# Reordered start-up of the hybrid layer: memory V before K, block 0 normalised by rows and transposed, earlier residual reload, new phase of the FFN raw-weight rotation

A Trainium2 kernel in Tile, reviewed for correctness before it was run.

## The reference

~~~python
import jax, jax.numpy as jnp
from jax import lax
import numpy as np
D_MODEL = 1024
BATCH = 1
SEQ = 1024
DEPTH = 1
N_MEM = 256
MIX_WIDTH = D_MODEL
POOL_WIDTH = MIX_WIDTH // 2
POOL_GROUPS = 4
POOL_GROUP_DIM = POOL_WIDTH // POOL_GROUPS
POOL_WINDOWS = (2, 4, 8, 16)
GLA_VALUE_WIDTH = MIX_WIDTH - POOL_WIDTH
GLA_KEY_WIDTH = GLA_VALUE_WIDTH // 2
GLA_HEADS = 4
GLA_DK = GLA_KEY_WIDTH // GLA_HEADS
GLA_DV = GLA_VALUE_WIDTH // GLA_HEADS
GLA_GATE_RANK = 16
GLA_GATE_NORMALIZER = 16.0
GLA_CHUNK = 64
OFF_Q = POOL_WIDTH
OFF_K = OFF_Q + GLA_KEY_WIDTH
OFF_V = OFF_K + GLA_KEY_WIDTH
OFF_G = OFF_V + GLA_VALUE_WIDTH
OFF_R = OFF_G + GLA_GATE_RANK
IN_PROJ_WIDTH = OFF_R + GLA_VALUE_WIDTH
XATTN_HEADS = 4
XATTN_HEAD_DIM = D_MODEL // XATTN_HEADS
D_FF = 2816
CONV_WIDTH = 3
EPS = 1e-6
kernel_name = 'hybrid_pool_gla_memxattn_convffn'
def rms_norm(x, w):
    x32 = x.astype(jnp.float32)
    y = x32 * lax.rsqrt(jnp.mean(x32 * x32, axis=-1, keepdims=True) + EPS)
    return (y * w.astype(jnp.float32)).astype(x.dtype)
def multiscale_pool(p, pool_w, pool_scale):
    b, s, _ = p.shape
    pg = p.reshape(b, s, POOL_GROUPS, POOL_GROUP_DIM)
    cs = jnp.cumsum(pg.astype(jnp.float32), axis=1)
    t = jnp.arange(s)
    pooled = []
    for g, w in enumerate(POOL_WINDOWS):
        c = cs[:, :, g]
        c_prev = jnp.pad(c, ((0, 0), (w, 0), (0, 0)))[:, :s]
        cnt = jnp.minimum(t + 1, w).astype(jnp.float32)[None, :, None]
        pooled.append((c - c_prev) / cnt)
    pooled = jnp.stack(pooled, axis=2).astype(p.dtype) - pg
    mixed = jnp.einsum('bsgc,gcd->bsgd', pooled, pool_w)
    return mixed.reshape(b, s, POOL_WIDTH) * pool_scale
def gla_chunked(q, k, v, log_g):
    b, h, s, dk = q.shape
    dv = v.shape[-1]
    nc = s // GLA_CHUNK
    f32 = jnp.float32
    q = q.astype(f32).reshape(b, h, nc, GLA_CHUNK, dk) * (dk ** -0.5)
    k = k.astype(f32).reshape(b, h, nc, GLA_CHUNK, dk)
    v = v.astype(f32).reshape(b, h, nc, GLA_CHUNK, dv)
    G = jnp.cumsum(log_g.astype(f32).reshape(b, h, nc, GLA_CHUNK, dk), axis=3)
    G_last = G[:, :, :, -1]
    q_dec = q * jnp.exp(G)
    k_dec = k * jnp.exp(-G)
    causal = jnp.tril(jnp.ones((GLA_CHUNK, GLA_CHUNK), dtype=bool))
    scores = jnp.where(causal, jnp.einsum('bhnid,bhnjd->bhnij', q_dec, k_dec), 0.0)
    o_intra = jnp.einsum('bhnij,bhnje->bhnie', scores, v)
    k_to_end = k * jnp.exp(G_last[:, :, :, None] - G)
    chunk_kv = jnp.einsum('bhnjd,bhnje->bhnde', k_to_end, v)
    decay = jnp.exp(G_last)
    def step(state, inp):
        dec, kv = inp
        return state * dec[..., None] + kv, state
    init = jnp.zeros((b, h, dk, dv), f32)
    _, prev_states = lax.scan(step, init, (jnp.moveaxis(decay, 2, 0), jnp.moveaxis(chunk_kv, 2, 0)))
    prev_states = jnp.moveaxis(prev_states, 0, 2)
    o_inter = jnp.einsum('bhnid,bhnde->bhnie', q_dec, prev_states)
    return (o_intra + o_inter).reshape(b, h, s, dv)
def hybrid_mixer(h, w_in, pool_w, pool_scale, gk_w2, gk_b, gla_norm_w, w_out):
    b, s, _ = h.shape
    proj = h @ w_in
    p = proj[..., :OFF_Q]
    q = proj[..., OFF_Q:OFF_K]
    k = proj[..., OFF_K:OFF_V]
    v = proj[..., OFF_V:OFF_G]
    g_low = proj[..., OFF_G:OFF_R]
    r = proj[..., OFF_R:]
    pool_out = multiscale_pool(p, pool_w, pool_scale)
    log_g = jax.nn.log_sigmoid((g_low @ gk_w2 + gk_b).astype(jnp.float32)) / GLA_GATE_NORMALIZER
    def heads(t, d):
        return t.reshape(b, s, GLA_HEADS, d).transpose(0, 2, 1, 3)
    o = gla_chunked(heads(q, GLA_DK), heads(k, GLA_DK), heads(v, GLA_DV), heads(log_g, GLA_DK))
    o = rms_norm(o, gla_norm_w).transpose(0, 2, 1, 3).reshape(b, s, GLA_VALUE_WIDTH).astype(h.dtype)
    gla_out = o * jax.nn.silu(r)
    return jnp.concatenate([pool_out, gla_out], axis=-1) @ w_out
def memory_cross_attention(h, mem_n, wq, wkv, wo):
    b, s, _ = h.shape
    m = mem_n.shape[1]
    q = (h @ wq).reshape(b, s, XATTN_HEADS, XATTN_HEAD_DIM)
    kv = mem_n @ wkv
    k = kv[..., :D_MODEL].reshape(b, m, XATTN_HEADS, XATTN_HEAD_DIM)
    v = kv[..., D_MODEL:].reshape(b, m, XATTN_HEADS, XATTN_HEAD_DIM)
    scores = jnp.einsum('bshd,bmhd->bhsm', q, k).astype(jnp.float32) * (XATTN_HEAD_DIM ** -0.5)
    probs = jax.nn.softmax(scores, axis=-1).astype(v.dtype)
    o = jnp.einsum('bhsm,bmhd->bshd', probs, v).reshape(b, s, D_MODEL)
    return o @ wo
def conv_ffn(h, w_up, conv_w, conv_b, w_down):
    s = h.shape[1]
    u = h @ w_up
    u_pad = jnp.pad(u, ((0, 0), (CONV_WIDTH - 1, 0), (0, 0)))
    u = conv_b + conv_w[0] * u_pad[:, 0:s] + conv_w[1] * u_pad[:, 1:1 + s] + conv_w[2] * u_pad[:, 2:2 + s]
    gate = u[..., :D_FF]
    val = u[..., D_FF:]
    return (jax.nn.silu(gate) * val) @ w_down
def setup_inputs(seed: int = 0) -> dict:
    key = jax.random.key(seed)
    ks = jax.random.split(key, 24)
    f32 = jnp.float32
    L = DEPTH
    def nrm(k, shape, scale):
        return jax.random.normal(k, shape, f32) * scale
    def gain(k, shape):
        return 1.0 + 0.05 * jax.random.normal(k, shape, f32)
    return {
        'x': jax.random.normal(ks[0], (BATCH, SEQ, D_MODEL), f32),
        'mem': jax.random.normal(ks[1], (BATCH, N_MEM, D_MODEL), f32),
        'norm_mix_w': gain(ks[2], (L, D_MODEL)),
        'w_in': nrm(ks[3], (L, D_MODEL, IN_PROJ_WIDTH), D_MODEL ** -0.5),
        'pool_w': nrm(ks[4], (L, POOL_GROUPS, POOL_GROUP_DIM, POOL_GROUP_DIM), POOL_GROUP_DIM ** -0.5),
        'pool_scale': 0.5 + 0.05 * jax.random.normal(ks[5], (L, POOL_WIDTH), f32),
        'gk_w2': nrm(ks[6], (L, GLA_GATE_RANK, GLA_KEY_WIDTH), GLA_GATE_RANK ** -0.5),
        'gk_b': nrm(ks[7], (L, GLA_KEY_WIDTH), 0.1),
        'gla_norm_w': gain(ks[8], (L, GLA_DV)),
        'w_out': nrm(ks[9], (L, MIX_WIDTH, D_MODEL), MIX_WIDTH ** -0.5),
        'norm_xattn_w': gain(ks[10], (L, D_MODEL)),
        'norm_mem_w': gain(ks[11], (L, D_MODEL)),
        'xattn_wq': nrm(ks[12], (L, D_MODEL, D_MODEL), D_MODEL ** -0.5),
        'xattn_wkv': nrm(ks[13], (L, D_MODEL, 2 * D_MODEL), D_MODEL ** -0.5),
        'xattn_wo': nrm(ks[14], (L, D_MODEL, D_MODEL), D_MODEL ** -0.5),
        'norm_ffn_w': gain(ks[15], (L, D_MODEL)),
        'ffn_w_up': nrm(ks[16], (L, D_MODEL, 2 * D_FF), D_MODEL ** -0.5),
        'ffn_conv_w': nrm(ks[17], (L, CONV_WIDTH, 2 * D_FF), CONV_WIDTH ** -0.5),
        'ffn_conv_b': nrm(ks[18], (L, 2 * D_FF), 0.01),
        'ffn_w_down': nrm(ks[19], (L, D_FF, D_MODEL), D_FF ** -0.5),
        'norm_final_w': gain(ks[20], (D_MODEL,)),
    }
def reference(x, mem, norm_mix_w, w_in, pool_w, pool_scale, gk_w2, gk_b, gla_norm_w, w_out,
              norm_xattn_w, norm_mem_w, xattn_wq, xattn_wkv, xattn_wo,
              norm_ffn_w, ffn_w_up, ffn_conv_w, ffn_conv_b, ffn_w_down, norm_final_w):
    for l in range(DEPTH):
        h = rms_norm(x, norm_mix_w[l])
        x = x + hybrid_mixer(h, w_in[l], pool_w[l], pool_scale[l], gk_w2[l], gk_b[l], gla_norm_w[l], w_out[l])
        h = rms_norm(x, norm_xattn_w[l])
        m = rms_norm(mem, norm_mem_w[l])
        x = x + memory_cross_attention(h, m, xattn_wq[l], xattn_wkv[l], xattn_wo[l])
        h = rms_norm(x, norm_ffn_w[l])
        x = x + conv_ffn(h, ffn_w_up[l], ffn_conv_w[l], ffn_conv_b[l], ffn_w_down[l])
    return rms_norm(x, norm_final_w)
_drawn_inputs = setup_inputs
def setup_inputs(seed=0):
    import zlib
    import numpy as np
    out = dict(_drawn_inputs(seed))
    spreads = {}
    factors = {'gk_b': 3.033,
     'norm_xattn_w': 8.0,
     'norm_mem_w': 7.453,
     'ffn_conv_b': 48.639,
     'norm_ffn_w': 8.0}
    for name, (base, spread) in spreads.items():
        noise = np.random.default_rng([zlib.crc32(name.encode()), seed]).standard_normal(out[name].shape)
        drawn = base * np.exp(spread * noise) if base else spread * noise
        out[name] = __import__('jax').numpy.asarray(drawn.astype(out[name].dtype))
    for name, factor in factors.items():
        out[name] = (out[name] * factor).astype(out[name].dtype)
    return out
~~~

## The kernel before

This version passed the check below.

Parts that the change does not touch are left out, as marked.

~~~python
from contextlib import ExitStack
import concourse.bass as bass
import concourse.tile as tile
from concourse import mybir
from concourse.masks import make_identity
from concourse._compat import with_exitstack
F32 = mybir.dt.float32
F32R = mybir.dt.float32r
AF = mybir.ActivationFunctionType
ALU = mybir.AluOpType
AX = mybir.AxisListType
PSUM = bass.MemoryType.PSUM
P = 128
T = 1024
D = 1024
KT = D // P
TB = 512
NB = T // TB
M = 256
DFF = 2816
NF = DFF // P
EPS = 1e-6
WINDOWS = (2, 4, 8, 16)
HALO = 16
HK = KT // 2
OFF_Q, OFF_K, OFF_V, OFF_R = 512, 768, 1024, 1552
class Pair:
    def __init__(self, hi, lo):
        self.hi, self.lo = hi, lo
    def __getitem__(self, idx):
        return Pair(self.hi[idx], self.lo[idx])
@with_exitstack
def hybrid_layer(ctx: ExitStack, tc: tile.TileContext, x, mem, w_in, pool_w, gk_w2, gk_b, w_out, norm_xattn_w,
                 wq, wkv, wo, norm_ffn_w, w_up, w_down, norm_final_w, xT, memT, vecs, out):
    nc = tc.nc
    const = ctx.enter_context(tc.tile_pool(name="const", bufs=1))
    big = ctx.enter_context(tc.tile_pool(name="big", bufs=40))
    wts = ctx.enter_context(tc.tile_pool(name="wts", bufs=4))
    tmp = ctx.enter_context(tc.tile_pool(name="tmp", bufs=6))
    small = ctx.enter_context(tc.tile_pool(name="small", bufs=8))
    first = ExitStack()
    mixc = first.enter_context(tc.tile_pool(name="mixc", bufs=1))
    psA = ctx.enter_context(tc.tile_pool(name="psA", bufs=5, space=PSUM))
    psB = ctx.enter_context(tc.tile_pool(name="psB", bufs=3, space=PSUM))
    pin = tc.keep_in_program_order
    uid = [0]
    turn = [0]
    def nm(s):
        uid[0] += 1
        return f"{s}{uid[0]}"
    def f4(*shape):
        return big.tile([P, *shape], F32, tag="big", name=nm("f"))
    def r4(*shape):
        return big.tile([P, *shape], F32R, tag="big", name=nm("r"))
    def t2(n=528):
        return tmp.tile([P, n], F32, tag="tmp", name=nm("t"))
    def sc(n):
        return small.tile([P, n], F32, tag="small", name=nm("s"))
    def bankA():
        return psA.tile([P, 512], F32, tag="psA", name=nm("pa"))
    def bankB():
        return psB.tile([P, 512], F32, tag="psB", name=nm("pb"))
    def bankU():
        turn[0] += 1
        return (bankA if turn[0] % 8 in (0, 1, 5, 6, 7) else bankB)()
# ... lines 66 to 76 left out
    def cols(src, c0):
        return chunk((src[:, c0:c0 + P].rearrange("(k p) c -> p k c", p=P), KT, P))
    def rows(src, k0, nk, c0, n, roomy=False):
        return chunk((src[k0 * P:(k0 + nk) * P, c0:c0 + n].rearrange("(k p) c -> p k c", p=P), nk, n), roomy)
    def wunit(src, a, b, roomy=False):
# ... lines 82 to 84 left out
        else:
            w = Pair(wts.tile([P, a, b], F32R, tag="whi", name=nm("wh")),
                     wts.tile([P, a, b], F32R, tag="wlo", name=nm("wl")))
# ... lines 88 to 93 left out
    def chunk(spec, lasting=False):
        src, a, b, roomy = *spec, early[0]
        raw = []
        def issue():
            if not raw:
                raw.append(f4(a, b) if roomy else wts.tile([P, a, b], F32, tag="wraw", bufs=2, name=nm("wr")))
                dma(raw[0], src)
        if roomy:
            issues.append(issue)
        def unit(half):
            issue()
            return wunit(raw[0][:, half * (a // 2):(half + 1) * (a // 2), :], a // 2, b, lasting)
        return [lambda: unit(0), lambda: unit(1)]
    early, issues = [False], []
    class Stream:
        AHEAD = 2
        def __init__(self):
            self.make, self.units, self.pos = [], [], 0
        def load(self, upto):
            while len(self.units) < min(upto, len(self.make)):
                self.units.append(self.make[len(self.units)]())
        def take(self, ahead=AHEAD):
            self.load(self.pos + 1 + ahead)
            w, self.units[self.pos] = self.units[self.pos], None
            self.pos += 1
            return w
    ws = Stream()
    starting, pinned = [True], [True]
    class Job:
        def __init__(self, specs, gen):
            self.specs, self.gen, self.done, self.open, self.limit = specs, gen, False, False, None
    plan = []
    def job(specs, gen):
        j = Job(specs, gen)
        for c in specs:
            ws.make.extend(c)
        plan.append(j)
        return j
    def step():
# ... lines 133 to 145 left out
        return 0.0
    def fill(us):
        while us > 0:
            c = step()
            if c is None:
                return
            us -= c
    def finish(j):
        while not j.done:
            plan[0].open, plan[0].limit = True, None
            step()
    def weave(chain):
        for us in chain:
            fill(us)
    def proj_feat(ps, h, n=TB):
        for k in range(KT):
            if k % 4 == 0:
                w = ws.take()
            mm3(ps, w[:, k % 4, :], h.k(k), k == 0, k == KT - 1)
            yield n * 3 / 2400
    def proj_tok(banks, feat, nk, step_k, n):
        for kc in range(0, nk, step_k // 2):
            w = ws.take()
            for i, ps in enumerate(banks):
                for kk in range(step_k // 2):
                    a = feat.k(kc + kk)
                    mm3(ps, a[:, i * P:(i + 1) * P], w[:, kk, :], kc + kk == 0, kc + kk == nk - 1)
                    yield n * 3 / 2400
    class Feat:
        def __init__(self, n, nk=KT):
            self.per = 1024 // n
            self.hi = [r4(self.per, n) for _ in range(nk // self.per)]
# ... lines 178 to 180 left out
        def slot(self, k):
            return Pair(self.hi[k // self.per], self.lo[k // self.per])
        def put(self, k0, nk, c0, n, src, scale=None):
            for j in range(0, nk, self.per):
                m = min(self.per, nk)
# ... lines 186 to 188 left out
    class Parts:
# ... lines 190 to 193 left out
        def slot(self, k):
            return self.parts[k // self.n].slot(k % self.n)
        def put(self, k0, nk, *a):
            self.parts[k0 // self.n].put(k0 % self.n, nk, *a)
    ident = const.tile([P, P], F32, name="ident")
    make_identity(nc, ident)
    halfneg = const.tile([P, 4], F32, name="halfneg")
    nc.gpsimd.memset(halfneg, -0.5)
    def dma(dst, src):
        ins = nc.sync.dma_start(out=dst, in_=src)
        if starting or pinned:
            pin(ins)
    def bcast_row(src, q=nc.gpsimd):
        w = f4(D)
        ins = q.dma_start(out=w, in_=src.partition_broadcast(P))
        if starting:
            pin(ins)
        return w
    def load_x(t):
        xt = f4(D)
        dma(xt, x[t * P:(t + 1) * P, :])
# ... lines 215 to 221 left out
    def normed(xt, wb, pool=None):
        y = pool.tile([P, D], F32, tag="y", name=nm("y")) if pool else f4(D)
        nc.vector.scalar_tensor_tensor(y, xt, inv_rms(xt, y), wb, ALU.mult, ALU.mult)
        return y
    def put_T(xn, feat, c0):
        pss = []
        for q in range(2):
            ps = bankB()
            for j in range(4):
                nc.tensor.transpose(ps[:, j * P:(j + 1) * P], xn[:, (4 * q + j) * P:(4 * q + j + 1) * P], ident)
            pss.append(ps.rearrange("p (k c) -> p k c", k=4))
            feat.put(4 * q, 4, c0, P, pss[q])
        return pss
    def norm_feat(tiles, wb, feat, lead=6.0):
        ahead = normed(tiles[0](), wb)
        yield lead
        for i in range(len(tiles)):
            xn = ahead
            if i + 1 < len(tiles):
                ahead = normed(tiles[i + 1](), wb)
            put_T(xn, feat, i * P)
            yield 5.0
    hmix = [None, None]
    vv, gl, kf, qf, rr, mixs = ([None, None] for _ in range(6))
    def vg_job(b):
        def gen():
            v = vv[b] = [f4(2, 512), f4(2, 512)]
            g = gl[b] = t2(64).rearrange("p (t c) -> p t c", t=4)
            for half in range(2):
                banks = [bankA() for _ in range(4)]
                yield from proj_tok([ps[:, 0:264] for ps in banks], hmix[b], KT, 4, 264)
                for i, ps in enumerate(banks):
                    vt = v[i // 2][:, i % 2, :]
                    if half == 0:
                        nc.scalar.activation(vt[:, 0:264], ps[:, 0:264], AF.Copy)
                    else:
                        nc.vector.tensor_copy(g[:, i, :], ps[:, 248:264])
                        nc.scalar.activation(vt[:, 264:512], ps[:, 0:248], AF.Copy)
        return job([rows(w_in, kc, 4, OFF_V + half * 264, 264) for half in range(2) for kc in (0, 4)], gen)
    def feat_job(src, c0, nf, h, evac, n=TB):
        def gen():
            for f in range(nf):
                ps = bankA()
                yield from proj_feat(ps[:, 0:n], h(), n)
                evac(f, ps[:, 0:n])
        return job([cols(src, c0 + f * P) for f in range(nf)], gen)
    def kq_job(b, off, dst):
        def evac(f, ps):
            if f == 0:
                dst[b] = f4(2, TB)
            nc.scalar.activation(dst[b][:, f, :], ps, AF.Copy)
        return feat_job(w_in, off, 2, lambda: hmix[b], evac)
    def r_job(b):
        def evac(f, ps):
            if f == 0:
                rr[b] = [f4(2, TB), f4(2, TB)]
            nc.scalar.activation(rr[b][f // 2][:, f % 2, :], ps, AF.Copy)
        return feat_job(w_in, OFF_R, 4, lambda: hmix[b], evac)
    def pool_mm(b, g, pooled):
        ps = bankB()
        nc.tensor.matmul(ps, poolw[:, g, :], pooled[:, 0:TB], start=True, stop=True)
        split(mixs[b].k(g), ps, pscale(g))
    def pool_job(b):
        def gen():
            pend = None
            for g, w in enumerate(WINDOWS):
                ps = bankA()
                yield from proj_feat(ps, hmix[b])
                pt = t2()
                nc.vector.tensor_copy(pt[:, 0:HALO], phalo[:, g, :])
# ... lines 292 to 302 left out
                nc.vector.scalar_tensor_tensor(pooled[:, 0:TB], s[:, HALO:], 1.0 / w, pt[:, HALO:], ALU.mult,
                                               ALU.subtract)
                if b == 0:
                    nc.vector.tensor_tensor(pooled[:, 0:w], s[:, HALO:HALO + w], invcnt[:, 0:w], ALU.mult)
                    nc.vector.tensor_tensor(pooled[:, 0:w], pooled[:, 0:w], pt[:, HALO:HALO + w], ALU.subtract)
                if pend:
                    pool_mm(*pend)
                    yield 0.9
                pend = (b, g, pooled)
            pool_mm(*pend)
        return job([cols(w_in, g * P) for g in range(4)], gen)
    xres = [None] * 8
    tiles = [0]
    def tile_job(src, feat, b, c0):
        def gen():
            us = [ws.take(0) for _ in range(8)]
            tiles[0] = 0
            for i in range(4):
                for h in range(2):
                    ps = bankA()
                    for k in range(KT):
                        mm3(ps[:, 0:256], feat().k(k)[:, i * P:(i + 1) * P], us[4 * h + k // 2][:, k % 2, :],
                            k == 0, k == KT - 1)
                        yield 0.32
                    xr = xres[4 * b + i][:, c0 + h * 256:c0 + (h + 1) * 256]
                    nc.vector.tensor_tensor(xr, ps[:, 0:256], xr, ALU.add)
                tiles[0] = i + 1
        return job([rows(src, kc, 4, c0 + h * 256, 256, h == 1) for h in range(2) for kc in (0, 4)], gen)
    def tok_job(src, feat, b, c0, n, reload=False):
        sk = 1024 // n
        def gen():
            banks = [bankA() for _ in range(4)]
            yield from proj_tok([ps[:, 0:n] for ps in banks], feat(), KT, sk, n)
            if reload:
                for i in range(4):
                    xres[4 * b + i] = load_x(4 * b + i)
            for i in range(4):
                xr = xres[4 * b + i][:, c0:c0 + n]
                nc.vector.tensor_tensor(xr, banks[i][:, 0:n], xr, ALU.add)
        return job([rows(src, kc, sk, c0, n) for kc in range(0, KT, sk)], gen)
    att = {}
    def kmem_evac(f, ps):
        if f == 0:
            att["K"] = Feat(M)
        k = t2(M)
        nc.vector.tensor_tensor(k, ps, att["rs"], ALU.mult)
        att["K"].put(f, 1, 0, M, k.unsqueeze(1))
    def vmem_gen():
        V = att["V"] = [Pair(r4(D), r4(D)) for _ in range(2)]
        for half in range(2):
            banks = [bankA() for _ in range(2)]
            yield from proj_tok(banks, att["m"], KT, 2, 512)
            for i in range(2):
                split(V[i][:, half * 512:(half + 1) * 512], banks[i], att["rsm"][i])
    hx, oo = [None, None], [None, None]
    def q_job(b, hd):
        def evac(f, ps):
            if f == 0:
                att["q", b, hd] = Feat(TB, 2)
            att["q", b, hd].put(f, 1, 0, TB, ps.unsqueeze(1), 0.0625)
        return feat_job(wq, hd * 256, 2, lambda: hx[b], evac)
    J = {}
    early[0] = True
    J["km"] = feat_job(wkv, 0, 8, lambda: att["m"], kmem_evac, M)
    J["vm"] = job([rows(wkv, kc, 2, D + half * 512, 512) for half in range(2) for kc in range(0, KT, 2)], vmem_gen)
    early[0] = False
    for b in range(NB):
        J["vg", b] = vg_job(b)
        J["k", b] = kq_job(b, OFF_K, kf)
        J["q", b] = kq_job(b, OFF_Q, qf)
        J["r", b] = r_job(b)
        J["p", b] = pool_job(b)
        for c0 in (0, 512):
            J["wout", b, c0] = tok_job(w_out, lambda b=b: mixs[b], b, c0, 512, c0 == 0)
    for hd in range(4):
        J["xq", 0, hd] = q_job(0, hd)
    for hd in range(4):
        J["xq", 1, hd] = q_job(1, hd)
        J["wo", 0, hd] = tok_job(wo, lambda: oo[0], 0, hd * 256, 256)
    J["wo", 1, 0] = tok_job(wo, lambda: oo[1], 1, 0, 512)
    J["wo", 1, 512] = tile_job(wo, lambda: oo[1], 1, 512)
    def allow(*keys):
        for k in keys:
            J[k].open = True
    def load_m(i):
        mt = f4(D)
        dma(mt, mem[i * P:(i + 1) * P, :])
        return mt
    vec = const.tile([P, 197], F32, name="vec")
    def wmix(k):
        return vec[:, 181 + k:182 + k]
    def wmem(k):
        return vec[:, 189 + k:190 + k]
    def spread_cols(rs, dst):
        ps = bankB()
        for i, r in enumerate(rs):
            o = t2(P)
            nc.vector.tensor_scalar(o, ident, 0.0, r, ALU.mult, ALU.add)
            nc.tensor.transpose(ps[:, i * P:(i + 1) * P], o, ident)
        nc.scalar.activation(dst, ps[:, 0:P * len(rs)], AF.Copy)
    def by_features(src, c0, n):
        ts = []
        for j in range(0, KT, 1024 // n):
            t = f4(1024 // n, n)
            dma(t, src[j * P:(j + 1024 // n) * P, c0:c0 + n].rearrange("(k p) c -> p k c", p=P))
            ts.append(t)
        return lambda k: ts[k * n // 1024][:, k % (1024 // n), :]
    pin(nc.scalar.dma_start(out=vec, in_=vecs))
    issues[0]()
    mT = by_features(memT, 0, M)
    for k in (1, 2):
        issues[k]()
    att["m"] = Feat(M)
    for h in range(2):
        ws.load(h + 1)
        for k in range(HK * h, HK * h + HK):
            att["m"].put(k, 1, 0, M, mT(k).unsqueeze(1), wmem(k))
    mts = [load_m(0), load_m(1)]
    issues[3]()
    xts = [load_x(0), load_x(1)]
    issues[4]()
    xts += [load_x(2), load_x(3)]
    rsm = att["rsm"] = [inv_rms(t, f4(D)) for t in mts]
    att["rs"] = f4(M)
    def mix_rows(b, tiles):
        rs = [inv_rms(t(), f4(D)) for t in tiles]
        xb = by_features(xT, b * TB, TB)
        yield 6.0
        rsx = f4(TB)
        spread_cols(rs, rsx)
        yield 2.0
        for k in range(KT):
            t = t2(TB)
            nc.vector.scalar_tensor_tensor(t, xb(k), wmix(k), rsx, ALU.mult, ALU.mult)
            split(hmix[b].k(k), t)
            yield 1.5
    hmix[0] = Feat(TB)
    tm = mixc.tile([P, 130], F32, name="tm")
    pin(nc.gpsimd.memset(tm, 0.0))
    pin(nc.gpsimd.memset(tm[0:64, 0:64], -0.0625))
    pin(nc.gpsimd.memset(tm[64:128, 64:128], 0.0625))
    pin(nc.gpsimd.memset(tm[0:64, 128:129], 0.0625))
    pin(nc.gpsimd.memset(tm[64:128, 129:130], 0.0625))
    nc.gpsimd.affine_select(out=tm[0:64, 0:64], in_=tm[0:64, 0:64], pattern=[[-1, 64]], compare_op=ALU.is_gt,
                            fill=0.0, base=0, channel_multiplier=1)
    nc.gpsimd.affine_select(out=tm[64:128, 64:128], in_=tm[64:128, 64:128], pattern=[[1, 64]],
                            compare_op=ALU.is_ge, fill=0.0, base=0, channel_multiplier=-1)
    invcnt = mixc.tile([P, 16], F32, name="invcnt")
    for t in range(16):
        pin(nc.gpsimd.memset(invcnt[:, t:t + 1], 1.0 / (t + 1)))
    glT = mixc.tile([17, TB], F32, name="glT")
    pin(nc.gpsimd.memset(glT, 1.0))
    qbd = mixc.tile([P, 2, 2, P], F32, name="qbd")
    pin(nc.gpsimd.memset(qbd, 0.0))
    state = mixc.tile([P, 2, P], F32, name="state")
    phalo = mixc.tile([P, 4, HALO], F32, name="phalo")
    pin(nc.gpsimd.memset(phalo, 0.0))
    gkw = mixc.tile([17, 256], F32, name="gkw")
    pin(nc.sync.dma_start(out=gkw[0:16, :], in_=gk_w2))
    pin(nc.sync.dma_start(out=gkw[16:17, :], in_=gk_b.rearrange("(o c) -> o c", o=1)))
    poolw = mixc.tile([P, 4, P], F32, name="poolw")
    pin(nc.sync.dma_start(out=poolw, in_=pool_w.rearrange("g c d -> c g d")))
    def cw(j, f):
        return vec[:, j * 44 + f:j * 44 + f + 1]
# ... lines 467 to 471 left out
    def gla(b):
# ... lines 473 to 479 left out
        for j in range(2):
# ... lines 481 to 485 left out
            nc.scalar.activation(a, ps, AF.Abs)
            zs.append((ps, a))
        for ps, a in zs:
            nc.scalar.activation(a, a, AF.Exp, scale=-1.0)
# ... lines 490 to 497 left out
        for c in range(4):
# ... lines 499 to 529 left out
            st3 = st.rearrange("p (h i) -> p h i", h=4)
            nc.gpsimd.affine_select(out=st3, in_=st3, pattern=[[0, 4], [1, P]], compare_op=ALU.is_ge, fill=0.0,
                                    base=0, channel_multiplier=-1)
            ps = bankB()
# ... lines 534 to 556 left out
                        nc.vector.tensor_tensor(state[ps_, :, :], kvd, state[ps_, :, :], ALU.add)
                for hp in range(2):
                    nc.vector.tensor_scalar(state[:, hp, :], state[:, hp, :], e1[:, hp, P + 1:P + 2], None, ALU.mult)
            on = t2(512)
            on3 = on.rearrange("p (h e) -> p h e", h=4)
            po3 = po.rearrange("p (h e) -> p h e", h=4)
            nc.scalar.activation(on, po, AF.Square)
            ss = sc(4)
            nc.vector.tensor_reduce(ss, on3, AX.X, ALU.add)
            nc.gpsimd.tensor_scalar(ss, ss, 1.0 / P, EPS, ALU.mult, ALU.add)
            rs = sc(4)
            nc.gpsimd.tensor_tensor(rs, ss, halfneg, ALU.pow)
            nc.vector.tensor_tensor(on3, po3, rs.unsqueeze(2).broadcast_to([P, 4, P]), ALU.mult)
            def close(on3=on3, c=c, cs=cs):
                finish(J["r", b])
                if c == 0:
                    for t in rr[b]:
                        nc.scalar.activation(t, t, AF.Silu)
                ps = bankB()
                for h in range(4):
                    nc.tensor.transpose(ps[:, h * P:(h + 1) * P], on3[:, h, :], ident)
                ps3 = ps.rearrange("p (h e) -> p h e", h=4)
                m = t2(512).rearrange("p (h e) -> p h e", h=4)
                for j in range(2):
                    nc.vector.scalar_tensor_tensor(m[:, 2 * j:2 * j + 2, :], ps3[:, 2 * j:2 * j + 2, :], gnw,
                                                   rr[b][j][:, :, cs], ALU.mult, ALU.mult)
                mixs[b].put(4, 4, c * P, P, m)
            pend = close
            yield 3.5
        yield 2.0
        pend()
    starting.clear()
    allow("km", "vm")
    fill(2.5)
    spread_cols(rsm, att["rs"])
    weave(mix_rows(0, [lambda i=i: xts[i] for i in range(4)]))
    finish(J["vm"])
    pinned.clear()
    mixs[0] = Feat(TB)
    finish(J["q", 0])
    allow(("r", 0), ("p", 0))
    J["wout", 0, 0].open, J["wout", 0, 0].limit = True, 16
    weave(gla(0))
    finish(J["p", 0])
    J["wout", 0, 0].limit = None
    allow(("wout", 0, 0), ("wout", 0, 512))
    hmix[1] = Feat(TB)
    weave(mix_rows(1, [lambda i=i: load_x(4 + i) for i in range(4)]))
    finish(J["q", 1])
    mixs[1] = Feat(TB)
    allow(("r", 1), ("p", 1))
    wb_x = bcast_row(norm_xattn_w)
    J["wout", 1, 0].open, J["wout", 1, 0].limit = True, 16
    weave(gla(1))
    finish(J["p", 1])
    J["wout", 1, 0].limit = None
    allow(("wout", 1, 0), ("wout", 1, 512))
    hx[0] = Feat(TB)
    weave(norm_feat([lambda i=i: xres[i] for i in range(4)], wb_x, hx[0]))
    def attend(b, hd):
        q, K, V = att["q", b, hd], att["K"], att["V"]
        if hd == 0:
            oo[b] = Parts(2)
        pT = Feat(TB, 2)
        prs = []
        for i in range(2):
            ps = bankB()
            for t in range(2):
                ts_ = slice((2 * i + t) * P, (2 * i + t + 1) * P)
# ... lines 626 to 637 left out
            for t in range(2):
                nc.vector.tensor_scalar(pr[:, t * M:(t + 1) * M], pr[:, t * M:(t + 1) * M],
                                        rc[:, t:t + 1], None, ALU.mult)
            prs.append(pr)
            yield 2.5 + i
        for i in range(2):
            ps = bankB()
            for mc in range(2):
                for t in range(2):
                    nc.tensor.transpose(ps[:, (2 * mc + t) * P:(2 * mc + t + 1) * P],
                                        prs[i][:, t * M + mc * P:t * M + (mc + 1) * P], ident)
            pT.put(0, 2, 2 * i * P, 2 * P, ps.rearrange("p (j t) -> p j t", j=2))
            yield 1.5 + i
        o = Feat(TB, 2)
        oo[b].parts.append(o)
        for e in range(2):
            f = 2 * hd + e
            ps = bankA()
            for mc in range(2):
                mm3(ps, V[mc][:, f * P:(f + 1) * P], pT.k(mc), mc == 0, mc == 1)
            o.put(e, 1, 0, TB, ps.unsqueeze(1))
    finish(J["wout", 1, 512])
    allow(("xq", 0, 0))
    hx[1] = Feat(TB)
    weave(norm_feat([lambda i=i: xres[4 + i] for i in range(4)], wb_x, hx[1]))
    finish(J["xq", 0, 0])
    for hd in range(4):
        nxt = ("xq", 0, hd + 1) if hd < 3 else ("xq", 1, 0)
        allow(nxt)
        weave(attend(0, hd))
        finish(J[nxt])
    for hd in range(4):
        finish(J["xq", 1, hd])
        allow(("wo", 0, hd))
        weave(attend(1, hd))
    finish(J["wo", 0, 3])
    allow(("wo", 1, 0), ("wo", 1, 512))
    wb_f = bcast_row(norm_ffn_w)
    first.close()
    ypool = ExitStack()
    ybuf = ypool.enter_context(tc.tile_pool(name="ybuf", bufs=2))
    dram = ctx.enter_context(tc.tile_pool(name="dram", bufs=1, space=bass.MemoryType.DRAM))
    XS = [dram.tile([P, D], F32, name=f"xd{t}", tag=f"xd{t}") for t in range(8)]
# ... lines 681 to 688 left out
    def quad(t):
        return t.rearrange("p (k c) -> p k c", k=HK)
    class Blocks:
        def __init__(self):
            self.first = Feat(TB)
            self.raw, self.done = {}, {}
        def rows_T(self, xn):
            out = []
            for q in range(2):
                p = bankB()
                for j in range(4):
                    nc.tensor.transpose(p[:, j * P:(j + 1) * P], xn[:, (4 * q + j) * P:(4 * q + j + 1) * P], ident)
                out.append(p)
            return out
        def half0(self, i, xn):
            r = f4(2, 512)
            self.raw["T3", i], self.raw["T4", i] = r[:, 0], r[:, 1]
            for q, p in enumerate(self.rows_T(xn)):
                self.first.put(4 * q, 4, i * P, P, quad(p))
                copy(r[:, q], p)
        def half1(self, i, xn):
            if "T2" not in self.done:
                self.done["T2"] = Feat(TB, HK)
            b12, b22 = self.rows_T(xn)
            r = f4(2, 512)
# ... lines 714 to 716 left out
            less(t, b22, r[:, 0])
            self.done["T2"].put(0, HK, i * P, P, quad(t))
            copy(r[:, 1], b22)
            less(t3, t, t3)
            less(t4, t4, t)
        def split(self, *names):
            for n in names:
                self.done[n] = Feat(TB, HK)
                for i in range(4):
                    self.done[n].put(0, HK, i * P, P, quad(self.raw.pop((n, i))))
        def __getitem__(self, n):
            if n in ("B11", "B21"):
                return lambda k: self.first.k(k + HK * (n == "B21"))
            return self.done[n].k
    HB = Blocks()
    def norm0(blocks, wb):
        ahead = normed(xres[0], wb)
        yield 6.0
        for i in range(4):
            xn = ahead
            if i < 3:
                ahead = normed(xres[i + 1], wb)
            blocks.half0(i, xn)
            yield 5.0
    weave(norm0(HB, wb_f))
    for t in range(4):
        spill(t)
    finish(J["wo", 1, 0])
    plan[0].open = True
    for i in range(4):
        while tiles[0] <= i:
            step()
        if i:
            HB.half1(i - 1, xn)
        xn = normed(xres[4 + i], wb_f, ybuf)
        spill(4 + i)
        if i == 2:
            ws.load(ws.pos + 4)
    finish(J["wo", 1, 512])
    ypool.close()
    upp = ExitStack()
    wsum = upp.enter_context(tc.tile_pool(name="wsum", bufs=2))
    def s2():
        return wsum.tile([P, 512], F32, tag="wsum", name=nm("ws"))
    NPRE = 3
    KH = NF // 2
    raws = [1]
    G = [dram.tile([P, 2, TB], F32, name=f"gd{f}", tag=f"gd{f}") for f in range(NF)]
    def padd(dst, a, b):
        nc.gpsimd.tensor_tensor(dst, a, b, ALU.add)
    def mm3c(ps, l, r, start, stop):
        kw = dict(skip_group_check=True)
        nc.tensor.matmul(ps, l.hi, r.hi, start=start, stop=False, **kw)
        nc.tensor.matmul(ps, l.hi, r.lo, start=False, stop=False, **kw)
        nc.tensor.matmul(ps, l.lo, r.hi, start=False, stop=stop, **kw)
    def product(ps, B, fresh):
        w = ws.take()
        for k in range(HK):
            mm3c(ps, w[:, k, :], B(k), fresh and k == 0, k == HK - 1)
            yield 0.7
    def raw_up(f, i):
        raws[0] += 1
        pool, tag, bufs = (wsum, "wraw3", 1) if raws[0] % 3 == 0 else (wts, "wraw", 2)
        t = pool.tile([P, KT, P], F32, tag=tag, bufs=bufs, name=nm("wr"))
        c0 = (i * NF + f) * P
        dma(t, w_up[:, c0:c0 + P].rearrange("(k p) c -> p k c", p=P))
        return t[:, 0:HK, :], t[:, HK:KT, :]
    def up_units(f, part):
        st = {}
        q = nc.vector if f < 2 else nc.gpsimd
        def v4():
            return s2().rearrange("p (k c) -> p k c", k=HK)
        def u1():
            st[11], st[12] = raw_up(f, 0)
            return wunit(st[11], HK, P)
        def u6():
            if 11 not in st:
                st[11], st[12] = raw_up(f, 0)
            st[21], st[22] = raw_up(f, 1)
            st[1], st[2] = v4(), v4()
            q.tensor_tensor(st[1], st[21], st[22], ALU.add)
            q.tensor_tensor(st[2], st[1], st[11], ALU.subtract)
            return wunit(st[2], HK, P)
        def u7():
            st[3] = v4()
            q.tensor_tensor(st[3], st[11], st[21], ALU.subtract)
            return wunit(st[3], HK, P)
        def u3():
            q.tensor_tensor(st[2], st[12], st[2], ALU.subtract)
            return wunit(st[2], HK, P)
        head = [u1, lambda: wunit(st[12], HK, P)]
        tail = [u6, lambda: wunit(st[1], HK, P), u7, u3, lambda: wunit(st[22], HK, P)]
        return {"pre": head, "post": tail, "all": head + tail}[part]
    begun = {}
    def up_pre(f):
        def gen():
            x, z = bankA(), bankA() if f < 2 else bankB()
            yield from product(x, HB["B11"], True)
            yield from product(z, HB["B21"], True)
            begun[f] = x, z
        return job([up_units(f, "pre")], gen)
    def conv(u, f):
        c = f4(2, TB)
# ... lines 820 to 824 left out
    def up(f):
        pre = f < NPRE
        def gen():
            if pre:
                x, z = begun.pop(f)
            else:
                x = bankU()
                yield from product(x, HB["B11"], True)
            sa, ug = f4(2, TB), f4(2, TB)
            copy(sa[:, 0, :], x)
            if not pre:
                z = bankU()
                yield from product(z, HB["B21"], True)
            add(ug[:, 0, :], z, sa[:, 0, :])
            yield from product(x, HB["T2"], False)
            copy(sa[:, 1, :], x)
            if f == NF - 1:
                down_ahead(4)
            y = bankB() if f in (0, 2) else bankA() if f == 1 else bankU()
            yield from product(y, HB["T1"], True)
            sb, uv = f4(2, TB), f4(2, TB)
            copy(sb[:, 1, :], y)
            yield from product(x, HB["T3"], False)
            copy(sb[:, 0, :], x)
            padd(uv[:, 1, :], sb[:, 0, :], sb[:, 1, :])
            yield from product(y, HB["B22"], False)
            add(ug[:, 1, :], y, sa[:, 1, :])
            cg = conv(ug, f)
            yield from product(x, HB["T4"], False)
            copy(uv[:, 0, :], x)
            cv = conv(uv, NF + f)
            nc.scalar.activation(cg, cg, AF.Silu)
            nc.vector.tensor_tensor(cg, cg, cv, ALU.mult)
            dma(G[f], cg)
        return job([up_units(f, "post" if pre else "all")], gen)
    R = [None] * 8
    a1, a2 = [None] * KH, [None] * KH
# ... lines 862 to 864 left out
    def raw_down(src, r):
        count[0] += 1
        if spare and count[0] % 2:
            t = spare[0].tile([P, 2, 512], F32, tag="draw", name=nm("wr"))
        else:
            t = wts.tile([P, 2, 512], F32, tag="wraw", bufs=2, name=nm("wr"))
# ... lines 871 to 873 left out
    def unit(src):
        if nunit[0] % 12 < 4:
            w = Pair(wts.tile([P, 512], F32R, tag="whi", name=nm("wh")),
                     wts.tile([P, 512], F32R, tag="wlo", name=nm("wl")))
# ... lines 878 to 918 left out
    def down_ahead(n):
        while len(ready) < n:
            ready.append(next(feed, None))
    def take():
        down_ahead(5)
        return ready.pop(0)
    LAST = 4
    def down():
        def banks():
            return [bankU() for _ in range(4)]
        def run(ps, fresh, stop):
# ... lines 930 to 933 left out
        def both(U, V, fu, fv, beside=None):
            for k in range(KH):
                yield from run(U, fu and k == 0, k == KH - 1)
                yield from run(V, fv and k == 0, k == KH - 1)
                if beside and k < 8:
                    beside(k)
# ... lines 940 to 947 left out
        X, Y = banks(), banks()
        yield from both(X, Y, True, True)
        for t in range(8):
            R[t] = f4(D)
# ... lines 952 to 955 left out
        for t in range(8):
            hs = (hi, lo)[t // 4]
            dma(R[t][:, hs], XS[t][:, hs])
        yield from both(X, Y, False, False)
        onto(0, hi, X)
        onto(0, hi, Y)
        turn[0] += 4
        Z = banks()
        wb = bcast_row(norm_final_w)
        yield from both(X, Z, False, True, residual)
        onto(4, hi, X)
        onto(0, lo, Z)
        sq = [sc(2) for _ in range(4)]
        for k in range(KH - LAST):
            yield from run(X, False, False)
            if k < 4:
                nc.sync.dma_start(out=out[k * P:(k + 1) * P, :], in_=normed(R[k], wb))
                y, r = t2(512), R[4 + k][:, hi]
                nc.scalar.activation(y, r, AF.Square, scale=1.0 / 32, accum_out=sq[k][:, 1:2])
# ... lines 975 to 977 left out
        for t in range(4):
            for i, (a, b) in enumerate(last):
                mm3c(X[t], a[:, t * P:(t + 1) * P], b, False, i == LAST - 1)
                yield 0.7
            s, rs = t2(512), sc(1)
            r, rh = R[4 + t][:, lo], R[4 + t][:, hi]
            add(r, X[t], r)
            nc.scalar.activation(s, r, AF.Square, scale=1.0 / 32, accum_out=sq[t][:, 0:1])
            nc.vector.tensor_tensor(r, r, wb[:, lo], ALU.mult)
            nc.gpsimd.tensor_tensor(rs, sq[t][:, 0:1], sq[t][:, 1:2], ALU.add)
            nc.gpsimd.tensor_tensor(rs, rs, halfneg[:, 0:1], ALU.pow)
            nc.vector.tensor_scalar(r, r, rs, None, ALU.mult)
            nc.scalar.activation(rh, rh, AF.Copy, scale=rs)
            for q, h, hs in ((nc.sync, r, lo), (nc.scalar, rh, hi)):
                q.dma_start(out=out[(4 + t) * P:(5 + t) * P, hs], in_=h)
    for f in range(NPRE):
        up_pre(f)
    for f in range(NF):
        up(f)
    plan[0].open = True
    fill(5.0)
    ws.load(ws.pos + 3)
    HB.half1(3, xn)
    while len(plan) > NF:
        finish(plan[0])
    HB.split("T1", "T3", "B22", "T4")
    for j in list(plan):
        finish(j)
    upp.close()
    spare.append(ctx.enter_context(tc.tile_pool(name="draw", bufs=2)))
    job([], down)
    finish(plan[0])
_INS = ["x", "mem", "w_in", "pool_w", "gk_w2", "gk_b", "w_out", "norm_xattn_w", "xattn_wq", "xattn_wkv", "xattn_wo",
        "norm_ffn_w", "ffn_w_up", "ffn_w_down", "norm_final_w", "xT", "memT", "vecs"]
def kernel(**inputs):
    import numpy as _np
    import concourse.bacc as _bacc
    from concourse.bass_utils import run_bass_kernel_spmd as _run
    nc = _bacc.Bacc("TRN2", target_bir_lowering=False, num_devices=1)
    given = {k: _np.asarray(v) if k == "norm_final_w" else _np.asarray(v)[0] for k, v in inputs.items()}
    given["xT"], given["memT"] = given["x"].T, given["mem"].T
    given["vecs"] = _np.concatenate([given[k].reshape(-1, P).T for k in (
        "ffn_conv_w", "ffn_conv_b", "pool_scale", "gla_norm_w", "norm_mix_w", "norm_mem_w")], axis=1)
    arrays, args = {}, []
    for name in _INS:
        a = _np.ascontiguousarray(given[name])
        arrays[f"in_{name}_dram"] = a
        args.append(nc.dram_tensor(f"in_{name}_dram", a.shape, mybir.dt.from_np(a.dtype), kind="ExternalInput").ap())
    args.append(nc.dram_tensor("out_0_dram", (T, D), F32, kind="ExternalOutput").ap())
    with tile.TileContext(nc) as tc:
        hybrid_layer(tc, *args)
    r = _run(nc, [arrays], core_ids=[0])
    return r.results[0]["out_0_dram"].reshape(1, T, D)
~~~

## The change

The change aims to get TensorE working sooner and keep it fed. The memory V projection now runs first, because it needs only per-token scales. Block 0 of the mixer input is built from row tiles with `norm_feat` while V's matmuls run, instead of from `xT`; K follows once V is finished. The start-up loads are interleaved with the weight chunks, the residual rows for `w_out` are fetched before its projection, and the FFN raw-weight rotation starts one position earlier.

~~~diff
--- before.py
+++ after.py
@@ -29,9 +29,10 @@
         self.hi, self.lo = hi, lo
     def __getitem__(self, idx):
         return Pair(self.hi[idx], self.lo[idx])
 @with_exitstack
-def hybrid_layer(ctx: ExitStack, tc: tile.TileContext, x, mem, w_in, pool_w, gk_w2, gk_b, w_out, norm_xattn_w,
+def hybrid_layer(ctx: ExitStack, tc: tile.TileContext, x, mem, norm_mix_w, w_in,
+                 pool_w, gk_w2, gk_b, w_out, norm_xattn_w,
                  wq, wkv, wo, norm_ffn_w, w_up, w_down, norm_final_w, xT, memT, vecs, out):
     nc = tc.nc
     const = ctx.enter_context(tc.tile_pool(name="const", bufs=1))
     big = ctx.enter_context(tc.tile_pool(name="big", bufs=40))
@@ -331,12 +332,12 @@
     def tok_job(src, feat, b, c0, n, reload=False):
         sk = 1024 // n
         def gen():
             banks = [bankA() for _ in range(4)]
-            yield from proj_tok([ps[:, 0:n] for ps in banks], feat(), KT, sk, n)
             if reload:
                 for i in range(4):
                     xres[4 * b + i] = load_x(4 * b + i)
+            yield from proj_tok([ps[:, 0:n] for ps in banks], feat(), KT, sk, n)
             for i in range(4):
                 xr = xres[4 * b + i][:, c0:c0 + n]
                 nc.vector.tensor_tensor(xr, banks[i][:, 0:n], xr, ALU.add)
         return job([rows(src, kc, sk, c0, n) for kc in range(0, KT, sk)], gen)
@@ -362,10 +363,10 @@
             att["q", b, hd].put(f, 1, 0, TB, ps.unsqueeze(1), 0.0625)
         return feat_job(wq, hd * 256, 2, lambda: hx[b], evac)
     J = {}
     early[0] = True
+    J["vm"] = job([rows(wkv, kc, 2, D + half * 512, 512) for half in range(2) for kc in range(0, KT, 2)], vmem_gen)
     J["km"] = feat_job(wkv, 0, 8, lambda: att["m"], kmem_evac, M)
-    J["vm"] = job([rows(wkv, kc, 2, D + half * 512, 512) for half in range(2) for kc in range(0, KT, 2)], vmem_gen)
     early[0] = False
     for b in range(NB):
         J["vg", b] = vg_job(b)
         J["k", b] = kq_job(b, OFF_K, kf)
@@ -409,20 +410,26 @@
         return lambda k: ts[k * n // 1024][:, k % (1024 // n), :]
     pin(nc.scalar.dma_start(out=vec, in_=vecs))
     issues[0]()
     mT = by_features(memT, 0, M)
-    for k in (1, 2):
-        issues[k]()
+    issues[1]()
+    issues[2]()
+    mts = [load_m(0)]
+    issues[3]()
+    mts.append(load_m(1))
+    issues[4]()
+    xts = [load_x(0)]
+    issues[5]()
+    wb_mix = bcast_row(norm_mix_w, nc.sync)
+    for i in (6, 7, 8):
+        xts.append(load_x(i - 5))
+        issues[i]()
     att["m"] = Feat(M)
-    for h in range(2):
-        ws.load(h + 1)
-        for k in range(HK * h, HK * h + HK):
-            att["m"].put(k, 1, 0, M, mT(k).unsqueeze(1), wmem(k))
-    mts = [load_m(0), load_m(1)]
-    issues[3]()
-    xts = [load_x(0), load_x(1)]
-    issues[4]()
-    xts += [load_x(2), load_x(3)]
+    ws.load(1)
+    for k in range(KT):
+        att["m"].put(k, 1, 0, M, mT(k).unsqueeze(1), wmem(k))
+        if k in (1, 4):
+            ws.load(2 + k // 4)
     rsm = att["rsm"] = [inv_rms(t, f4(D)) for t in mts]
     att["rs"] = f4(M)
     def mix_rows(b, tiles):
         rs = [inv_rms(t(), f4(D)) for t in tiles]
@@ -585,13 +592,16 @@
             yield 3.5
         yield 2.0
         pend()
     starting.clear()
-    allow("km", "vm")
-    fill(2.5)
+    allow("vm")
+    fill(12.0)
+    weave(norm_feat([lambda i=i: xts[i] for i in range(4)], wb_mix, hmix[0], 3.0))
+    finish(J["vm"])
+    allow("km")
+    fill(2.0)
     spread_cols(rsm, att["rs"])
-    weave(mix_rows(0, [lambda i=i: xts[i] for i in range(4)]))
-    finish(J["vm"])
+    finish(J["km"])
     pinned.clear()
     mixs[0] = Feat(TB)
     finish(J["q", 0])
     allow(("r", 0), ("p", 0))
@@ -759,9 +769,9 @@
     def s2():
         return wsum.tile([P, 512], F32, tag="wsum", name=nm("ws"))
     NPRE = 3
     KH = NF // 2
-    raws = [1]
+    raws = [0]
     G = [dram.tile([P, 2, TB], F32, name=f"gd{f}", tag=f"gd{f}") for f in range(NF)]
     def padd(dst, a, b):
         nc.gpsimd.tensor_tensor(dst, a, b, ALU.add)
     def mm3c(ps, l, r, start, stop):
@@ -1006,9 +1016,10 @@
     upp.close()
     spare.append(ctx.enter_context(tc.tile_pool(name="draw", bufs=2)))
     job([], down)
     finish(plan[0])
-_INS = ["x", "mem", "w_in", "pool_w", "gk_w2", "gk_b", "w_out", "norm_xattn_w", "xattn_wq", "xattn_wkv", "xattn_wo",
+_INS = ["x", "mem", "norm_mix_w", "w_in",
+        "pool_w", "gk_w2", "gk_b", "w_out", "norm_xattn_w", "xattn_wq", "xattn_wkv", "xattn_wo",
         "norm_ffn_w", "ffn_w_up", "ffn_w_down", "norm_final_w", "xT", "memT", "vecs"]
 def kernel(**inputs):
     import numpy as _np
     import concourse.bacc as _bacc
~~~

## The check

The check is the build for the chip, then a run in the instruction-level simulator with its race detector on. The run must end, and the outputs must be finite and agree with the reference within bounds. The ways it can end:

A. it passes
B. a data race: two accesses to the same memory (SBUF, PSUM or DRAM) that nothing orders, a PSUM bank conflict among them
C. a semaphore race: a wait that different increments can meet, or an increment or clear that is not ordered with a wait and can change what the wait sees
D. deadlock or hang: instructions wait on each other for ever, whether the build finds the cycle, the simulator stops, or the run times out
E. NaN or inf turns up in an output or on the way
F. wrong values: finite, but they differ from the reference by more than the check allows
G. a read of memory that was never written or still holds another tile's data, or an access out of bounds
H. the build refuses the kernel: no space, an operand or instruction that the hardware rules do not allow, or a check of the builder such as low-precision accumulation
I. the chip stops the program with an error

## The review, before the run

**Job and weight order.** `J["vm"]` is now created before `J["km"]`, so `plan`, `ws.make` and `issues` all change together. Issues 0–7 are V chunks and 8–15 are K chunks. V takes 8 units per half, and 4 chunks of 2 units supply them. The preloads `ws.load(1)`, then `2 + k // 4` at k = 1 and 4, make units 0, 1 and 2. These come from chunks 0 and 1, both already issued, and use three of the four `whi`/`wlo` slots. Safe.

**`att["rs"]` before use.** `kmem_evac` reads it, and `spread_cols(rsm, att["rs"])` writes it after `fill(2.0)`. Each K step costs 256·3/2400 = 0.32, so the fill takes 7 steps. The first evacuation comes on the ninth. The write therefore precedes the read in program order. V's `split` uses `att["rsm"]`, which is set before any fill. Closed.

**Block 0 features.** `norm_feat` into `Feat(TB)` is the path already used for `hx`. It computes x · inv_rms · w, as the reference does. Four `put_T` calls at columns `i * P` cover all 512 columns of every k, so nothing unwritten is read. `put_T` needs two of three `psB` banks, and V's two sets of two fit in the five `psA` banks.

**New input.** `norm_mix_w` sits at the same position in `_INS` and in the signature, with shape (1024,) after `[0]`. `vecs` still carries it for block 1's `wmix`. The broadcast on `nc.sync` only repeats a source and is pinned in order.

**`big` slots at start (40).** Pinned loads are nine raws, two `mT`, two `mts`, four x tiles and `wb_mix`, 18 in all. Adding `m` (4), scratch (2), `hmix[0]` (8), `rs` (1), two y tiles and V (4) gives 39 even if nothing were freed. By the time V is written, raws, `mT` and `mts` have been released. Safe.

**Early reload in `tok_job`.** Four `xres` tiles now live through the projection. The job starts only after the pool job, so `hmix[b]` has had its last reader.
- During `mix_rows(1)`: K/V 8, mixs 8, xres 4, xT 4, rsx 1, hmix 8 = 33.
- During `norm_feat` for `hx[0]`: K/V 8, xres 8, mixs 8, wb 1, hx 8, y 2 = 35.
- During `gla(1)`: four tiles replace the eight of `hmix[1]`, so demand falls.

The job gains no yields, so `limit = 16` still stops after the four pool k-tiles.

**`raws = [0]`.** This deserves the least trust. `raw_up` numbers for `f >= 3` are 2f+4 and 2f+5. For f = 21 they are 46 and 47, neither divisible by 3, so both raws occupy the two `wraw` slots in `wts`. Previously they were 47 and 48, and one lay in `wsum`.

At that point `down_ahead(4)` asks for another `wraw` tile, while `u3` (reads `st[12]`) and the last unit (reads `st[22]`) are still to come in program order. Three live tiles on two slots would be a cycle if the order were strict.

It is not strict. `q.tensor_tensor(st[2], st[12], st[2])` writes no new tile and depends only on `u6`'s split of `st[2]`. It can be scheduled ahead and frees the first raw. The down load then proceeds, and nothing that frees the slot waits on it. The hidden body of `feed` and the starting value of `nunit` keep some doubt: down units in `whi` ahead of `u3` would tighten this.

**`wsum` over `ybuf`.** `HB.half1(3, xn)` still follows `ypool.close()`. The first `wraw3` tile (now f = 2) is requested just before it, by `ws.load(ws.pos + 3)`. It is also still the first tag opened in `wsum`, so the layout is as before. `half1` needs no `wsum` or `wts` slot, so it cannot be blocked by that load.

**Races and numerics.** All ordering comes from Tile dependencies, and there are no manual semaphores. The three-product fp32r split is unchanged.

A 0.81, B 0.02, C 0.01, D 0.10, E 0.01, F 0.02, G 0.01, H 0.02, I 0.00.

Forecast: A

## The result

The version passed the check. It also gave the right result on a Trainium2 chip.

## An earlier try

An earlier version of this change read memory that it had not written, or went out of bounds:

~~~text
RuntimeError: Attempt to read data for sbuf tensor f35_168 (id: 43) accessed memory that's potentially conflicting with
  - f11_108 (line 52, id: 19)
~~~

From that version to this one:

~~~diff
--- before.py
+++ after.py
@@ -24,19 +24,20 @@
 HALO = 16
 HK = KT // 2
 OFF_Q, OFF_K, OFF_V, OFF_R = 512, 768, 1024, 1552
 class Pair:
     def __init__(self, hi, lo):
         self.hi, self.lo = hi, lo
     def __getitem__(self, idx):
         return Pair(self.hi[idx], self.lo[idx])
 @with_exitstack
-def hybrid_layer(ctx: ExitStack, tc: tile.TileContext, x, mem, norm_mix_w, w_in, pool_w, gk_w2, gk_b, w_out, norm_xattn_w,
+def hybrid_layer(ctx: ExitStack, tc: tile.TileContext, x, mem, norm_mix_w, w_in,
+                 pool_w, gk_w2, gk_b, w_out, norm_xattn_w,
                  wq, wkv, wo, norm_ffn_w, w_up, w_down, norm_final_w, xT, memT, vecs, out):
     nc = tc.nc
     const = ctx.enter_context(tc.tile_pool(name="const", bufs=1))
     big = ctx.enter_context(tc.tile_pool(name="big", bufs=40))
     wts = ctx.enter_context(tc.tile_pool(name="wts", bufs=4))
     tmp = ctx.enter_context(tc.tile_pool(name="tmp", bufs=6))
     small = ctx.enter_context(tc.tile_pool(name="small", bufs=8))
     first = ExitStack()
     mixc = first.enter_context(tc.tile_pool(name="mixc", bufs=1))
@@ -586,22 +587,23 @@
                 for j in range(2):
                     nc.vector.scalar_tensor_tensor(m[:, 2 * j:2 * j + 2, :], ps3[:, 2 * j:2 * j + 2, :], gnw,
                                                    rr[b][j][:, :, cs], ALU.mult, ALU.mult)
                 mixs[b].put(4, 4, c * P, P, m)
             pend = close
             yield 3.5
         yield 2.0
         pend()
     starting.clear()
-    allow("vm", "km")
+    allow("vm")
     fill(12.0)
     weave(norm_feat([lambda i=i: xts[i] for i in range(4)], wb_mix, hmix[0], 3.0))
     finish(J["vm"])
+    allow("km")
     fill(2.0)
     spread_cols(rsm, att["rs"])
     finish(J["km"])
     pinned.clear()
     mixs[0] = Feat(TB)
     finish(J["q", 0])
     allow(("r", 0), ("p", 0))
     J["wout", 0, 0].open, J["wout", 0, 0].limit = True, 16
     weave(gla(0))
@@ -1009,19 +1011,20 @@
     while len(plan) > NF:
         finish(plan[0])
     HB.split("T1", "T3", "B22", "T4")
     for j in list(plan):
         finish(j)
     upp.close()
     spare.append(ctx.enter_context(tc.tile_pool(name="draw", bufs=2)))
     job([], down)
     finish(plan[0])
-_INS = ["x", "mem", "norm_mix_w", "w_in", "pool_w", "gk_w2", "gk_b", "w_out", "norm_xattn_w", "xattn_wq", "xattn_wkv", "xattn_wo",
+_INS = ["x", "mem", "norm_mix_w", "w_in",
+        "pool_w", "gk_w2", "gk_b", "w_out", "norm_xattn_w", "xattn_wq", "xattn_wkv", "xattn_wo",
         "norm_ffn_w", "ffn_w_up", "ffn_w_down", "norm_final_w", "xT", "memT", "vecs"]
 def kernel(**inputs):
     import numpy as _np
     import concourse.bacc as _bacc
     from concourse.bass_utils import run_bass_kernel_spmd as _run
     nc = _bacc.Bacc("TRN2", target_bir_lowering=False, num_devices=1)
     given = {k: _np.asarray(v) if k == "norm_final_w" else _np.asarray(v)[0] for k, v in inputs.items()}
     given["xT"], given["memT"] = given["x"].T, given["mem"].T
     given["vecs"] = _np.concatenate([given[k].reshape(-1, P).T for k in (
~~~

## Which parts matter

Each of these was run through the same check:

- the change without its part at lines 335 to 335 (from `yield from proj_tok([ps[:, 0:n] for ps in banks], feat(), KT, sk, n)`) of the kernel before: was refused by the build ("AssertionError: matmul output free dimension mismatch: expected 264 (rhs free dimension), but got 512 /   line 143, in step: for cost in j.gen: /   line 336, in gen: yield from proj_tok([ps[:, 0:n] for ps in banks], feat(), KT, sk, n)")

## Why

**`att["rs"]` before its first write.** This is the place that broke, and the earlier try decides it. `att["rs"] = f4(M)` only names a tile, which gets its slot at its first write. The writer is `spread_cols(rsm, att["rs"])`, and the reader is `kmem_evac`, with `nc.vector.tensor_tensor(k, ps, att["rs"], ALU.mult)`.

What must hold is program order in the generated code. Tile can order a read after a write only if the write was emitted first.

The earlier try had `allow("vm", "km")` before `fill(12.0)`. V costs 2 · 8 · 2 = 32 steps of 512·3/2400 = 0.64, or 20.48 µs. The budget up to `finish(J["vm"])` is 12 from the fill plus 3 + 4 · 5 from `norm_feat`, or 35. About 14.5 µs spill into K, and one K evacuation needs only 8 · 0.32 = 2.56. K therefore evacuates during the weave, when `att["rs"]` has no data and no slot.

The tool reported a read of `f35_168` that conflicts with `f11_108`. Counting `nm` calls in the printed start-up code, the eleventh is the raw chunk of `issues[5]()`. The count to 35 runs through left-out bodies, so naming f35 as `att["rs"]` rests on the order above, not on the number.

Apart from two lines re-wrapped without change, the step to this version only moves `allow("km")` below `finish(J["vm"])`. While K is closed, spare budget cannot spend itself there. Then `fill(2.0)` runs seven K steps, and the first evacuation comes on the ninth. A fill above 2.56 would bring the fault back (not run).

**Order of the two jobs.** `J["vm"]` must also be created first. `finish` opens `plan[0]`, whatever it is. With K still in front, `finish(J["vm"])` would run K to its end before `spread_cols` (not run).

**Weight stream.** Units are taken strictly in `ws.make` order, so each job must take exactly what it registered. The run with the old `yield from proj_tok(...)` kept shows the cost of a slip. The generator of every `tok_job`, reloading or not, then holds the projection twice.

`wout` at block 0, column 0 takes its own 8 units and then the 8 of column 512. The column-512 job next meets the units of `vg` for block 1, which are 264 wide. This fits the message "expected 264 (rhs free dimension), but got 512". The move of the reload is thus a pair of edits, one added line and one removed. That run says nothing else about the earlier reload.

**Block 0 features.** `norm_feat` writes all four column blocks of `hmix[0]` before `finish(J["q", 0])` reads them. The argument `norm_mix_w` stands third among the inputs in both `_INS` and the signature, so positions agree.

**Slots at the start.** With nothing freed but two of the four `y` tiles, the 18 pinned loads, `m`, scratch, `hmix[0]`, `rs`, two `y` tiles and V come to 39 of the 40 slots of `big`. The build finished, so no cycle over slots was found.

**`raws = [0]`.** At f = 21 the two raw chunks now both use `wraw`, beside `down_ahead(4)`. The full version built and ran with this, so it does no harm here.

**Not settled.** No run isolates `raws = [0]`, the start-up load order or the earlier reload. They are known to be safe only together. The bodies of `step`, `inv_rms` and `feed` are left out.

## On a chip

The result states that this version also gave the right result on a Trainium2 chip, so correctness is not left open for that run. The Trainium skill's page "PSUM — Partial Sum Buffer" says the written-bits on the chip are all set straight after `nrt_init` and later are as the previous kernel left them. The number of chip runs and the speed gained are not shown.

## The review in hindsight

The forecast was right. The deciding step was the count under "`att["rs"]` before use": "the fill takes 7 steps. The first evacuation comes on the ninth." That is the boundary the earlier try crossed.

There is a real gap in that step. It counts only `fill(2.0)` and never says why K cannot start during `fill(12.0)` or the weave, which together offer 35 µs against V's 20.48. The reason is the position of `allow("km")`, after `finish(J["vm"])`. With both jobs opened at once, the same sentence would have read just as well and been false.

The ranking reflects the same gap, though nothing in the result contradicts it. The least trust went to `raws = [0]`, with 0.10 on D, and G got 0.01, although G is how the near neighbour of this version failed.

A smaller slip is "By the time V is written, raws, `mT` and `mts` have been released." When the first half of V is evacuated, units 0 to 9 have been loaded, so chunks 5 to 8 are still raw. It does no harm, because the total of 39 counts every raw, `mT` and `mts` as still held. That total does count only two of the four `y` tiles, so "even if nothing were freed" is not exact: all four would make 41.

## What to carry to other kernels

When filler work is interleaved by a time budget, add up the whole budget spent before each tile's first write and compare it with the steps until the filler's first read of that tile. A job that reads a late-written tile needs a gate, or a small enough budget before the write, so that the writer is emitted before the job's first read of that tile, because spare budget flows into the next open job. When jobs draw from one shared stream, check that each takes exactly the units it registered: a surplus can pass unnoticed while the shapes agree and show up, if at all, in a later job, as the 264 against 512 mismatch did.
